# A change to a kernel

A Trainium2 kernel in raw Bass. Each change is traced through the code before it is run; then its result is given, and at the end why.

## The inputs

From the reference program:

~~~python
D_MODEL = 2048
BATCH = 1
SEQ = 256
DEPTH = 2
GRID_W = 64
CTX_LEN = 256
D_MLSTM = D_MODEL // 2
N_MLSTM_HEADS = 4
MLSTM_HEAD_DIM = D_MLSTM // N_MLSTM_HEADS
MLSTM_CHUNK = 64
QK_CONV = 3
N_DIR = 2
D_POOL = D_MODEL - D_MLSTM
POOL_WINDOWS = (2, 4, 8, 16)
N_POOL_GROUPS = len(POOL_WINDOWS)
POOL_GROUP_DIM = D_POOL // N_POOL_GROUPS
N_GATE = 2 * N_DIR * N_MLSTM_HEADS
N_IN_EVEN = 5 * D_MLSTM + N_GATE + 2 * D_POOL
EVEN_SPLITS = (D_MLSTM, 2 * D_MLSTM, 3 * D_MLSTM, 4 * D_MLSTM, 5 * D_MLSTM,
               5 * D_MLSTM + N_GATE, 5 * D_MLSTM + N_GATE + D_POOL)
D_SGU = D_MODEL
N_SGU_HEADS = 8
SGU_HEAD_DIM = D_SGU // N_SGU_HEADS
SGU_CHUNK = 128
N_IN_ODD = 3 * D_SGU
N_EVEN = (DEPTH + 1) // 2
N_ODD = DEPTH // 2
DEEPNORM_ALPHA = (2.0 * DEPTH) ** 0.25
DEEPNORM_BETA = (8.0 * DEPTH) ** -0.25
LN_EPS = 1e-5
DEPTH_2 = 1
N_MEM = 256
RET_HEADS = 8
RET_QK_DIM = 128
RET_V_DIM = 256
D_RET_QK = RET_HEADS * RET_QK_DIM
D_RET_V = RET_HEADS * RET_V_DIM
def setup_inputs(seed=0):
    out = dict(first_inputs(seed))
    for name, value in second_inputs(seed + 1).items():
        if name != "x":
            out[name + "_2"] = value
    return out
def setup_inputs(seed=0):
    import zlib
    import numpy as np
    out = dict(_drawn_inputs(seed))
    spreads = {}
    factors = {'ctx': 5.785,
     'c_ctx': 3.019,
     'ada_b': 4.972,
     'conv_qk': 4.685,
     'b_igate': 200.0,
     'b_fgate': 2.854,
     'mh_norm_g': 8.0,
     'pool_scale': 8.0,
     'sgu_ln_g': 8.0,
     'sgu_ln_b': 8.0,
     'b_sp': 7.042,
     'norm_mix_w_2': 7.474,
     'ret_gn_w_2': 8.0,
     'rnn_conv_b_2': 8.0,
     'rg_b_a_2': 38.954,
     'rg_b_x_2': 29.124,
     'norm_xa_w_2': 8.0,
     'norm_mem_w_2': 8.0,
     'norm_ffn_w_2': 19.94,
     'ffn_conv_b_2': 39.084,
     'final_norm_w_2': 20.14}
    for name, (base, spread) in spreads.items():
        noise = np.random.default_rng([zlib.crc32(name.encode()), seed]).standard_normal(out[name].shape)
        drawn = base * np.exp(spread * noise) if base else spread * noise
        out[name] = __import__('jax').numpy.asarray(drawn.astype(out[name].dtype))
    for name, factor in factors.items():
        out[name] = (out[name] * factor).astype(out[name].dtype)
    return out
~~~

## The kernel

This version passes the check below. Parts that the changes do not touch are left out, as marked.

~~~python
from contextlib import ExitStack
import numpy as np
import concourse.bass as bass
import concourse.mybir as mybir
F32 = mybir.dt.float32
F32R = mybir.dt.float32r
I32 = mybir.dt.int32
ALU = mybir.AluOpType
ACT = mybir.ActivationFunctionType
AX = mybir.AxisListType.X
P = 128
T = 256
# ... lines 13 to 26 left out
FC = FF // P
# ... lines 28 to 54 left out
class Stage:
    def __init__(self, name, weights, mode, iters, group_units=DC // KU, groups=2, ada=None, gate=False, act=1, dve=0, ready=0, first_unit=0):
# ... lines 57 to 71 left out
        if gate:
            at = self.kinds.index(("w", 0, 3, True)) + 1
            self.kinds[at:at] = [("x", 0, k, k == GATE_UNITS - 1) for k in range(GATE_UNITS)]
# ... lines 75 to 146 left out
for _s in STAGES:
    for _j in MOD_AT.get(_s.name, ()):
        MOD_PLACE[_s.name, _j] = len(MOD_PLACE)
assert len(MOD_PLACE) == 2 * MOD_CHUNKS
MOD_AHEAD = 5
CTX_AT = STAGE["mem_k"].n - 7
MOD_TURN = CTX_AT - 2
LAM_AT = 8
CTX_LOAD_AT = 84
MEM_SQUARE_AT = {2: 0, 5: 1, 8: 2, 11: 3}
MEM_SUM_AT = {7: 0, 10: 1, 13: 2, 15: 3}
MEM_ROOT_AT, MEM_SCALE_AT, MEM_TURN_AT, MEM_TAKE_AT = 16, 17, 22, 27
TURN_KEYS_AT = (6, 8)
CTX_ROWS_AT = 6
EXP_AT = 9
COLUMNS_AT = 11
LATE_KEYS_AT = 2
STATES_AT = 9
assert all(kind[0] == "w" for kind in STAGE["mem_k"].kinds[MOD_TURN - 1:])
KV_GROUP = {"mem_k": 0, "mem_va": 4, "mem_vb": 5}
MEM_AT = [12 + 2 * q for q in range(8)]
LN_AT = 3
# ... lines 169 to 177 stand in the diff
for _place, _n in MOD_PLACE.items():
    MOD_ISSUE.setdefault(_order[_order.index(_place) + MOD_AHEAD], []).append(_n)
SECTIONS = [
    ("cond", 0, 2, 2), ("mem_pair", 0, 4, 0), ("mem_norm", 2, 5, 1), ("mod", 1, 0, 1),
    ("ctx_gates", 3, 4, 3), ("first_keys", 0, 0, 4), ("lat_exp", 0, 1, 2), ("states", 8, 8, 4), ("lat_gates", 1, 1, 2),
    ("mlstm", 24, 16, 24), ("mh_norm", 2, 3, 2), ("pool", 4, 4, 0), ("ln0", 1, 1, 1), ("sgu_pair", 0, 8, 8),
    ("sgu_mix", 5, 2, 6), ("angles", 0, 1, 2), ("lam", 0, 1, 1), ("ln1", 1, 1, 1), ("mix_norm", 1, 5, 8), ("mix_pair", 0, 8, 8), ("retention", 20, 13, 10),
    ("rglru", 16, 36, 16), ("xa_norm", 1, 1, 0), ("attention", 12, 12, 8),
    ("ffn_norm", 1, 1, 0), ("final", 1, 1, 4),
]
BEFORE, AFTER = {}, {}
_c = dict(pe=0, act=0, dve=0)
for _name, *_n in SECTIONS:
    BEFORE[_name] = dict(_c)
    _c = {k: _c[k] + n for k, n in zip(("pe", "act", "dve"), _n)}
    AFTER[_name] = dict(_c)
SCORES_AT = 13
MASKED_AT = 15
class MlstmStep:
    scores = staticmethod(lambda r: r + 1 if r < 2 else 3 * r - 1)
    products = staticmethod(lambda r: 3 * r + 3 if r < 7 else 23)
    results = staticmethod(lambda r: 3 * r + 4 if r < 7 else 24)
# ... lines 200 to 209 left out
HEAD_STEP = {at: h for h, at in enumerate(HEAD_AT)}
# ... lines 211 to 222 left out
class Steps:
    def __init__(self, eng, own, sems):
        self.eng, self.own, self.sems, self.at, self.n = eng, own, sems, 0, 0
    def wait(self, **need):
        for k, n in need.items():
            self.eng.wait_ge(self.sems[k], BEFORE[SECTIONS[self.at][0]][k] + n)
    def done(self, instruction):
        instruction.then_inc(self.sems[self.own], 1)
        self.n += 1
    def end(self, name):
        assert SECTIONS[self.at][0] == name, (name, SECTIONS[self.at])
        before, after = BEFORE[name][self.own], AFTER[name][self.own]
        assert self.n == after - before, (name, self.own, self.n, after - before)
        self.n = 0
        self.at += 1
class Count:
    def __init__(self):
        self.v, self.i, self.step = 0, None, 0
    def add(self, n=1):
        self.v += n
        return self.at()
    def at(self):
        return self.v if self.i is None else self.i * self.step + self.v
def rounds(eng, n, *counts):
    before = [c.v for c, _ in counts]
# ... lines 248 to 263 left out
def build(nc, t):
    ctx = ExitStack()
    with ctx:
        at = [-(-nc.sbuf_base // 64) * 64]
        def place(name, shape, dt, offset):
            return nc.alloc_sbuf_tensor_at(name, shape, dt, offset=offset)
        def sb(name, shape, dt=F32):
            size = -(-int(np.prod(shape[1:])) * 4 // 32) * 32
            at[0] += size
            return place(name, shape, dt, at[0] - size)
# ... lines 274 to 278 left out
        a_pair_at = at[0]
        a_pair = sb("a_pair", [P, 2, DC, T], F32R)
        a_hi, a_lo = Half(a_pair, 0), Half(a_pair, 1)
        work = at[0]
        at[0] += 88 * 1024
        def wk(name, shape, offset, dt=F32):
            assert offset + int(np.prod(shape[1:])) * 4 <= 88 * 1024, name
            return place(name, shape, dt, work + offset)
# ... lines 287 to 339 left out
        soft = wk("soft", [P, 16], 84 * K)
        h_pair = place("h_pair", [P, 2, FC, T], F32R, a_pair_at)
        f_pair = wk("f_pair", [P, 2, DC, T], 56 * K, F32R)
        f_hi, f_lo = Half(f_pair, 0), Half(f_pair, 1)
        assert a_pair_at + 2 * FC * T * 4 == work + 56 * K
        h_hi, h_lo = Half(h_pair, 0), Half(h_pair, 1)
        y_out = wk("y_out", [P, DC, T], 56 * K)
        cond_wide_at = at[0]
        cond_wide = sb("cond_wide", [P, D])
        mod_raw = sb("mod_raw", [P, MOD_RING, KU * NCOL])
        mod_rows = place("mod_rows", [4, 32 * P], F32, cond_wide_at)
        assert at[0] - cond_wide_at >= 32 * P * 4
        mod_sums = sb("mod_sums", [P, MOD_CHUNKS, 2])
        prm = sb("prm", [P, N_PARAM])
        ident = sb("ident", [P, P])
        ones = sb("ones", [P, P])
        pick = sb("pick", [4, 4, P])
        mod = sb("mod", [P, 96, 2])
        buf_a = sb("buf_a", [P, 4, T])
        buf_b = sb("buf_b", [P, 4, T])
        buf_c = sb("buf_c", [P, 4, T])
        mean = sb("mean", [P, T])
        token_scale = place("token_scale", [P, T], F32, at[0] - T * 4)
# ... lines 363 to 368 stand in the diff
        stats = sb("stats", [P, 16, 6])
        moments = sb("moments", [P, 16, 2])
        tiny = sb("tiny", [P, 24])
        mem_scale = tiny[:, 22:24]
        lam = sb("lam", [P, 4, 16])
        lam_tmp = sb("lam_tmp", [P, 16])
        both_affine = sb("both_affine", [P, 2, 16])
        assert at[0] <= nc.sbuf_usable_end, (at[0], nc.sbuf_usable_end)
        acc = ctx.enter_context(nc.psum_tensor("acc", [P, 4, NCOL], F32))
        msc = ctx.enter_context(nc.psum_tensor("msc", [P, 4, NCOL], F32))
        def scaled_keys(r):
            return flat(keys_more if r % 4 >= 2 else buf_c)[:, (r % 2) * 2 * MLSTM_D:(r % 2 + 1) * 2 * MLSTM_D]
        def ratio(c, n=1):
            slab = ratio_first if c < DC // 2 else ratio_last
            return slab[:, c % (DC // 2):c % (DC // 2) + n, :].rearrange("p a b -> p (a b)")
        def flat(tile):
            return tile[:].rearrange("p a b -> p (a b)")
        def col(name, c):
            return prm[:, bass.ds(COL[name] + c, 1)]
        def bank(stage, g):
            return 2 * ((stage.g0 + g) % 2)
        def main_part(stage, g):
            return acc[:, bank(stage, g):bank(stage, g) + 2, 0:T]
# ... lines 392 to 410 left out
        pe_step, act_step, dve_step = sem("pe_step"), sem("act_step"), sem("dve_step")
# ... lines 412 to 422 left out
        def loaded(stage, j, i=0):
            place = ring_place(stage, j)
            return raw_landed[place % RING], i * (stage.n // RING * 16) + 16 * (place // RING + 1)
        @block.sync
        def _(sp):
# ... lines 428 to 456 left out
            def load(stage):
                for i in rounds(sp, stage.iters):
                    for j, (kind, g, k, _) in enumerate(stage.kinds):
# ... lines 460 to 484 left out
                        if kind == "w":
                            src, at_ = t[stage.weights], i * stage.n_w + (stage.first_unit + g * stage.group_units + k)
                        else:
                            src, at_ = t["w_gate"], k
                        landed, _ = loaded(stage, j)
                        nc.sync.dma_start(raw[:, ring_place(stage, j) % RING].rearrange("p a b -> p (a b)"),
                                          src[bass.ds(at_, 1), :, :].rearrange("a p n -> p (a n)")).then_inc(landed, 16)
# ... lines 492 to 516 left out
        def _(pe):
# ... lines 518 to 590 left out
            def column_sums(steps_of=(1, 2, 3, 4)):
                for q in range(4):
                    steps.wait(dve=steps_of[q])
                    mm = pe.matmul(msc[:, 0, 0:T], ones[:], buf_b[:, q, :], start=(q == 0), stop=(q == 3))
                steps.done(mm)
            def sums_of(stage, with_mean=False):
                for q in range(4):
                    pe.wait_ge(dve_done, DVE_DONE[stage] - STAGE[stage].dve * STAGE[stage].iters // 4 * (3 - q))
                    if with_mean:
                        pe.matmul(msc[:, 1, 0:T], ones[:], buf_c[:, q, :], start=(q == 0), stop=(q == 3))
                    mm = pe.matmul(msc[:, 0, 0:T], ones[:], buf_b[:, q, :], start=(q == 0), stop=(q == 3))
# ... lines 602 to 695 left out
            for r in range(8):
# ... lines 697 to 710 left out
                for tt in range(2):
                    seen = [j for j in range(2) if (j <= tt if d == 0 else j >= tt)]
                    for j in seen:
                        mm = pe.matmul(acc[:, tt, 0:VA], buf_c[:, first + j, tt * P:(tt + 1) * P], va[:, j, h, :],
# ... lines 715 to 778 left out
                        mm = pe.matmul(msc[:, h // 4, (h % 4) * P:(h % 4 + 1) * P], ones[:], w_sp[:, h, :],
                                       start=(h % 4 == 0), stop=True, skip_group_check=True)
                    steps.done(mm)
            run("sgu_v", b_pair, PAIR["mem_va"], batch=2, side=row_sums)
            def mix(j):
                if j not in MIX_AT:
                    return
                q = MIX_AT.index(j)
                steps.wait(dve=2 + q)
                for c in range(4):
                    for n in range(2):
                        mm = pe.matmul(two_chunks(2, c, n), sgu_tok[:, n, (4 * q + c) * P:(4 * q + c + 1) * P],
                                       w_sp[:, (4 * q + c) // 2, :], start=(c % 2 == 0 and n == 0), stop=True,
                                       skip_group_check=True)
                steps.done(mm)
            run("sgu_u", b_pair, PAIR["sgu"], side=mix)
            steps.end("sgu_mix")
            run("sgu_z", b_pair, PAIR["sgu"])
            run("odd_out", a_pair, PAIR["sgu"], batch=4)
            def second_norm(j):
                if j == LN_AT:
                    steps.end("angles")
                    steps.end("lam")
                    sums_of("odd_out", with_mean=True)
                    steps.end("ln1")
                if j == MIX_SUMS_AT:
                    column_sums((3, 5, 7, 8))
                    steps.end("mix_norm")
                    steps.end("mix_pair")
            run("mem_vb", b_pair, PAIR["mem_vb"], side=second_norm)
            run("ret_q", a_pair, PAIR["mem_vb"], batch=2)
            run("ret_k", a_pair, PAIR["mix"])
            def heads(first):
                def side(j):
                    h = HEAD_STEP.get(first + j)
                    if h is not None:
                        if h == 0:
                            pe.wait_ge(dve_done, DVE_DONE["ret_k"])
                        if h >= 2:
                            steps.wait(dve=1 + h - 2)
                        for k in range(2):
                            mm = pe.matmul(msc[:, h % 2, k * T:(k + 1) * T], kf[:, h, k * P:(k + 1) * P], qf[:, h, :],
                                           start=(k == 0), stop=True, skip_group_check=True)
                        steps.done(mm)
                    h = HEAD_STEP.get(first + j - 2)
                    if h is not None:
                        buf = buf_b if h % 2 == 0 else buf_c
                        pe.wait_ge(act_done, ACT_DONE["ret_k"] + h // 2 + 1)
                        steps.wait(dve=1 + h)
                        if h >= 2:
                            steps.wait(act=1 + h - 2)
                        cols = slice(h * RET_V, (h + 1) * RET_V)
                        out = msc[:, 2 + h % 2, :]
                        pe.matmul(out[:, 0:RET_V], buf[:, 0, 0:P], v_ret[:, 0, cols], start=True, stop=True,
                                  skip_group_check=True)
                        pe.matmul(out[:, RET_V:2 * RET_V], buf[:, 0, P:T], v_ret[:, 0, cols], start=False, stop=False,
                                  skip_group_check=True)
                        steps.done(pe.matmul(out[:, RET_V:2 * RET_V], buf[:, 1, P:T], v_ret[:, 1, cols],
# ... lines 837 to 925 left out
            for h in range(8):
                pe.wait_ge(dve_done, DVE_DONE["ffn_down"] - 2 * (7 - h))
                mm = pe.matmul(msc[:, 0, 0:T], ones[:], (buf_c if h % 2 else buf_b)[:, h // 2, :], start=(h == 0), stop=(h == 7))
            steps.done(mm)
            steps.end("final")
        def raw_of(stage, i, j):
# ... lines 932 to 935 left out
            place = ring_place(stage, j)
            return raw[:, place % RING], raw_landed[place % RING], i * (stage.n // RING * 16) + 16 * (place // RING + 1)
# ... lines 938 to 969 left out
        def _(act):
# ... lines 971 to 979 left out
            def ran(instruction):
                instruction.then_inc(act_done, 1)
                done.add()
# ... lines 983 to 987 left out
            def run(name, group, side=None, by_half=False):
# ... lines 989 to 992 left out
                def finish(i, g, n_used):
                    act.wait_ge(unit_used, n_used)
                    act.wait_ge(acc_free, i * stage.groups + (stage.g0 + g + 2))
                    if stage.mode == "T":
                        if dve.v:
                            act.wait_ge(dve_done, dve.at())
# ... lines 999 to 1006 left out
            both = flat(buf_a)
            def on_buffer(func, scale=1.0):
                def group(i, g):
                    nc.scalar.activation(both, both, func, scale=scale)
                    act.drain()
                    ran(act.nop())
                return group
            def on_slab(slab, func, scale=1.0):
                def group(i, g):
                    part_ = flat(slab)[:, bass.ds(i * (8 * T) + g * (4 * T), 4 * T)]
                    ran(nc.scalar.activation(part_, part_, func, scale=scale))
                return group
            def to_tokens(name, slab):
                def group(i, g):
                    first = bank(STAGE[name], g)
                    nc.scalar.copy(slab[:, :, bass.ds(i * (2 * NCOL) + g * NCOL, NCOL)],
                                   acc[:, first:first + 2, :]).then_inc(acc_free, 1)
                    act.drain()
                    ran(act.nop())
                return group
            def to_pair(hi, chunk=0, scale=1.0, func=None):
                def group(i, g):
                    if func:
                        on_buffer(func)(i, g)
                    def rest():
                        act.wait_ge(dve_done, dve.add())
                        ran(nc.scalar.activation(flat(hi)[:, bass.ds(chunk * T + i * (8 * T) + g * (4 * T), 4 * T)],
                                                 flat(buf_b), ACT.Copy, scale=scale))
# ... lines 1035 to 1051 left out
            def high_part(hi, q, name, after=None):
# ... lines 1053 to 1055 left out
                steps.done(nc.scalar.copy(hi[:, 2 * q:2 * q + 2, :], buf_a[:, 2 * (q % 2):2 * (q % 2) + 2, :]))
# ... lines 1057 to 1094 left out
            def store_keys(i, g):
# ... lines 1096 to 1098 left out
                ran(act.nop())
            def store_values(name):
                def group(i, g):
# ... lines 1102 to 1111 left out
                    ran(act.nop())
# ... lines 1113 to 1120 left out
            def conv_silu(dst, last_later=False):
                def group(i, g):
# ... lines 1123 to 1126 left out
                    def rest():
                        act.wait_ge(dve_done, dve.add())
                        ran(nc.scalar.activation(dst[:, 4 * g:4 * g + 4, :].rearrange("p a b -> p (a b)"), flat(buf_b),
# ... lines 1130 to 1132 left out
            def values(i, g):
# ... lines 1134 to 1138 left out
                ran(act.nop())
# ... lines 1140 to 1145 left out
            def last_keys(name):
                act.wait_ge(dve_done, DVE_DONE[name])
                nc.scalar.activation(kf[:, 4:8, :].rearrange("p a b -> p (a b)"), flat(buf_b), ACT.Silu).then_inc(act_done, 1)
# ... lines 1149 to 1216 left out
            nc.scalar.activation(qf[:, 4:8, :].rearrange("p a b -> p (a b)"), flat(buf_b), ACT.Silu).then_inc(act_done, 1)
# ... lines 1218 to 1223 left out
            def output_gate(i, g):
# ... lines 1225 to 1227 left out
                ran(act.nop())
# ... lines 1229 to 1261 left out
            def modulated(layer):
                def group(i, g):
                    act.wait_ge(mod_ready, 1 + layer)
                    for m in range(4):
                        nc.scalar.activation(buf_a[:, m, :], buf_a[:, m, :], ACT.Copy,
                                             scale=mod[:, bass.ds(i * 8 + (48 * layer + 32 + 4 * g + m), 1), 0])
                    act.drain()
                    ran(act.nop())
                return group
            def with_squares(group):
                def wrapped(i, g):
                    if group:
                        group(i, g)
                    def rest():
                        act.wait_ge(dve_done, dve.add())
                        ran(nc.scalar.activation(both, flat(x)[:, bass.ds(i * (8 * T) + g * (4 * T), 4 * T)], ACT.Square))
# ... lines 1278 to 1307 left out
            run("mem_va", store_values("mem_va"), side=sgu_chunks)
            run("sgu_v", to_tokens("sgu_v", sgu_tok), side=row_sums)
            def deviations(j):
                if j == 2:
                    steps.wait(dve=1)
                    steps.done(nc.scalar.activation(tiny[:, 0:2], moments[:, 0:2, 1], ACT.Sqrt, bias=tiny[:, 20:21]))
            run("sgu_u", with_dve(None), side=deviations)
            steps.end("sgu_mix")
            run("sgu_z", to_pair(a_hi, func=ACT.Silu))
            def second_memory(j):
                mem_again(b_hi, 3, "sgu_z")(j)
                if j == ANGLES_AT + 1:
                    steps.wait(dve=1)
                    nc.scalar.activation(angle[:, 2, :], angle[:, 1, :], ACT.Sin, scale=col("rot_sign", 0))
                    steps.done(nc.scalar.activation(angle[:, 3, :], angle[:, 1, :], ACT.Sin, scale=0.5))
                    steps.end("angles")
                if j == LAM_AT + 1:
                    steps.wait(dve=1)
                    steps.done(nc.scalar.activation(lam[:, 1, :], lam[:, 0, :], ACT.Exp, scale=-1.0))
                    steps.end("lam")
            run("odd_out", with_squares(modulated(1)), side=second_memory)
            def mix_chunks(j):
                if j == LN_AT:
                    layer_norm("ln1")
                q = SQUARES_AT.get(j)
                if q is not None:
                    steps.wait(dve=(1, 2, 4, 6)[q])
                    buf = buf_a if q % 2 == 0 else buf_c
                    for m in range(4):
                        c = 4 * q + m
                        mm = nc.scalar.activation(buf[:, m, :], x[:, c, :], ACT.Square, bias=col("post_ln_b", 16 + c),
                                                  scale=col("post_ln_g", 16 + c))
                    steps.done(mm)
                    act.drain()
                    for m in range(4):
                        affine(1, 4 * q + m)
                if j == MIX_SUMS_AT:
                    rms("mix_norm")
                high_part(a_hi, j - MIX_NORM_AT - 1, "mix_pair")
            run("mem_vb", store_values("mem_vb"), side=mix_chunks)
            def halves(slab, g):
                for a in range(2):
                    nc.scalar.copy(both[64 * a:64 * a + 64, :], flat(slab)[64 - 64 * a:128 - 64 * a, g * (4 * T):(g + 1) * (4 * T)])
                act.drain()
                ran(act.nop())
                dve.add()
            run("ret_q", lambda i, g: halves(qf, g))
            run("ret_k", lambda i, g: halves(kf, g))
            def heads(first):
                def side(j):
                    h = HEAD_STEP.get(first + j - 2)
                    if h is not None:
                        steps.wait(pe=2 * h + 2)
# ... lines 1361 to 1386 left out
            def rg_gates(first):
                def side(j):
# ... lines 1389 to 1396 left out
                    nc.scalar.activation(buf_b[:, c % 2, :], msc[:, c % 2, 0:T], ACT.Tanh, bias=lam[:, 1, c:c + 1], scale=0.5)
                    steps.done(nc.scalar.activation(buf_b[:, 2 + c % 2, :], msc[:, c % 2, T:2 * T], ACT.Tanh,
                                                    bias=lam[:, 2, c:c + 1], scale=0.5))
                    act.drain()
                    nc.scalar.activation(buf_c[:, c % 2, :], buf_b[:, c % 2, :], ACT.Tanh, bias=lam[:, 0, c:c + 1],
                                         scale=lam[:, 0, c:c + 1])
                    steps.done(nc.scalar.activation(rec_a[:, c, :], buf_b[:, c % 2, :], ACT.Exp, bias=lam[:, 3, c:c + 1],
# ... lines 1404 to 1413 left out
            def scaled_and_squares(hi, weight):
                def group(i, g):
                    def rest():
# ... lines 1417 to 1419 left out
                        ran(mm)
                        if g % 2:
                            ran(nc.scalar.activation(both, flat(x)[:, (g - 1) * (2 * T):(g + 1) * (2 * T)], ACT.Square))
# ... lines 1423 to 1453 left out
            def gate_and_value(first, i, g):
                half = g % 2
                dst = buf_b if g < 2 else buf_c
                act.wait_ge(dve_done, dve.add())
                for m in range(2 * half, 2 * half + 2):
                    at_ = FC * (g // 2) + 4 * first + m
                    mm = nc.scalar.activation(dst[:, m, :], buf_a[:, m, :], ACT.Identity, bias=prm[:, bass.ds(i * 4 + (COL["ffn_conv_b"] + at_), 1)],
                                              scale=prm[:, bass.ds(i * 4 + (COL["ffn_conv_w"] + 4 * FC + at_), 1)])
                ran(mm)
                def rest():
                    act.wait_ge(dve_done, dve.add())
                    part = flat(dst)[:, half * (2 * T):(half + 1) * (2 * T)]
                    if g < 2:
                        ran(nc.scalar.activation(part, part, ACT.Silu))
                    else:
                        ran(nc.scalar.copy(flat(h_hi)[:, bass.ds(i * (4 * T) + (first * (4 * T) + half * (2 * T)), 2 * T)], part))
# ... lines 1470 to 1472 left out
            def squares_and_weighted(i, g):
                def rest():
# ... lines 1475 to 1477 left out
                    ran(nc.scalar.activation(both[:, part], flat(x)[:, first * T:(first + 2) * T], ACT.Square))
# ... lines 1479 to 1482 left out
            def weighted(first):
                for c in range(first, first + 2):
                    mm = nc.scalar.activation(y_out[:, c, :], x[:, c, :], ACT.Copy, scale=col("final_norm", c))
                ran(mm)
# ... lines 1487 to 1517 left out
        def _(dve):
# ... lines 1519 to 1545 left out
            def ran(instruction):
                instruction.then_inc(dve_done, 1)
                done.add()
# ... lines 1549 to 1562 left out
            def run(name, group, between=None, side=None, dest=None, scale=None, by_half=False):
                stage = STAGE[name]
                def finish(i, g, n_used):
# ... lines 1566 to 1573 left out
                    out = dest(i, g) if dest else buf_a[:, 2 * (g % 2):2 * (g % 2) + 2, :]
# ... lines 1575 to 1577 left out
                    def whole():
                        dve.drain()
                        if scale:
                            mm = vec.tensor_tensor(out, out, bcast(scale, 2), ALU.mult)
                            if g % 2 or by_half:
                                ran(mm)
# ... lines 1584 to 1599 left out
            def in_slab(slab):
                return lambda i, g: slab[:, bass.ds(i * 8 + 2 * g, 2), :]
            def finished(i, g):
                ran(dve.drain())
# ... lines 1604 to 1617 left out
            def pair_step(hi, lo, make, q, name, before=None):
                if 2 <= q < 10:
                    p = q - 2
                    steps.wait(act=p + 1)
                    vec.tensor_tensor(lo[:, 2 * p:2 * p + 2, :], buf_a[:, 2 * (p % 2):2 * (p % 2) + 2, :],
                                      hi[:, 2 * p:2 * p + 2, :].bitcast(F32), ALU.subtract).then_inc(pair_ready, 1)
                if 0 <= q < 8:
# ... lines 1625 to 1627 left out
                    for c in range(2):
                        mm = make(buf_a[:, 2 * (q % 2) + c, :], 2 * q + c)
# ... lines 1630 to 1670 left out
            def low(hi, lo, q):
                vec.tensor_tensor(lo[:, 2 * q:2 * q + 2, :], buf_a[:, 2 * (q % 2):2 * (q % 2) + 2, :],
# ... lines 1673 to 1735 left out
            def modulated(q, slab, which, n):
                for c in range(2 * q, 2 * q + 2):
                    vec.tensor_scalar(buf_a[:, 2 * (q % 2) + c % 2, :], slab[:, c, :], mod[:, 16 + c, which:which + 1],
# ... lines 1739 to 1749 left out
            def conv3(first):
                def weight(tap, m):
                    return col("conv_qk", 16 * tap + first + m)
                for m in range(4):
                    vec.tensor_scalar(buf_b[:, m, :], buf_a[:, m, :], weight(1, m), None, ALU.mult)
                dve.drain()
                for m in range(4):
                    vec.scalar_tensor_tensor(buf_b[:, m, 1:T], buf_a[:, m, 0:T - 1], weight(0, m), buf_b[:, m, 1:T],
                                             ALU.mult, ALU.add)
                dve.drain()
                for m in range(4):
                    mm = vec.scalar_tensor_tensor(buf_b[:, m, 0:T - 1], buf_a[:, m, 1:T], weight(2, m),
                                                  buf_b[:, m, 0:T - 1], ALU.mult, ALU.add)
                return mm
            def conv_qk(first):
                def group(i, g):
                    if act_at.v:
                        dve.wait_ge(act_done, act_at.at())
                    ran(conv3(first + 4 * g))
# ... lines 1769 to 1777 left out
            def ctx_rows():
                dve.wait_ge(gate_rows, 1)
                decays()
                vec.tensor_reduce(small[:, 0:2], rows[:, 4:6, :], AX, ALU.max)
# ... lines 1782 to 1850 left out
            def weighted(r):
                steps.wait(act=MlstmStep.exps(r))
                first = 2 * (r % 2)
                steps.done(vec.scalar_tensor_tensor(buf_c[:, first:first + 2, :].rearrange("p a b -> p (a b)"),
# ... lines 1855 to 1895 left out
            def output_gate(i, g):
                wait_act()
                part = h_tok[:, :, g * NCOL:(g + 1) * NCOL]
                ran(vec.scalar_tensor_tensor(part, buf_a[:].rearrange("p (a b) t -> p a (b t)", a=2), 1.0, part,
# ... lines 1900 to 1913 left out
                    dve.drain()
                    for n in range(8):
                        part = h_tok[:, n // 4, (n % 4) * MLSTM_D:(n % 4 + 1) * MLSTM_D]
                        mm = vec.tensor_scalar(part, part, moments[:, n, 0:1], tiny[:, 8 + n:9 + n], ALU.subtract, ALU.mult)
                    steps.done(mm)
            run("pool_u", none(), side=normalise_mlstm)
            steps.end("mh_norm")
            def gate_to_pair(factor, hi, lo, chunk=0):
                def group(i, g):
                    wait_act()
                    at_ = i * (8 * T) + g * (4 * T)
                    ran(vec.tensor_tensor(flat(buf_b), flat(buf_a), flat(factor)[:, bass.ds(at_, 4 * T)], ALU.mult))
                    def rest():
                        wait_act()
                        at_ = chunk * T + i * (8 * T) + g * (4 * T)
                        vec.tensor_tensor(flat(lo)[:, bass.ds(at_, 4 * T)], flat(buf_b),
                                          flat(hi)[:, bass.ds(at_, 4 * T)].bitcast(F32),
                                          ALU.subtract).then_inc(pair_ready, 1)
                    return rest
                return group
            dve.wait_ge(act_step, AFTER["mh_norm"]["act"])
            run("mlstm_z", gate_to_pair(h_feat, b_hi, b_lo))
# ... lines 1936 to 1941 stand in the diff
                        wait_act()
                    part = flat(x)[:, bass.ds(i * (8 * T) + g * (4 * T), 4 * T)]
                    ran(vec.scalar_tensor_tensor(part, part, scale, flat(buf_a), ALU.mult, ALU.add))
                    def rest():
# ... lines 1946 to 1956 stand in the diff
                steps.wait(pe=1)
                vec.tensor_scalar(mean[:], msc[:, 1, 0:T], 1.0 / D, None, ALU.mult)
                dve.drain()
                vec.tensor_tensor(rstd[:], mean[:], mean[:], ALU.mult)
                dve.drain()
                steps.done(vec.scalar_tensor_tensor(spare[:], msc[:, 0, 0:T], 1.0 / D, rstd[:], ALU.mult, ALU.subtract))
                steps.wait(act=1)
                vec.reciprocal(rstd[:], rstd[:])
                steps.end(name)
            def normalised(c, n):
                part = x[:, c:c + n, :]
                vec.tensor_tensor(part, part, bcast(mean, n), ALU.subtract)
                dve.drain()
                mm = vec.tensor_tensor(part, part, bcast(rstd, n), ALU.mult)
                dve.drain()
                return mm
            def mem_again(hi, lo, n, j):
                if j - 1 not in MEM_AT:
                    return
                q = MEM_AT.index(j - 1)
                dve.wait_ge(chunks_high, 8 * n + q + 1)
                for c in range(2 * q, 2 * q + 2):
# ... lines 1979 to 2010 left out
            def normalise_and_mix(j):
# ... lines 2012 to 2029 left out
                if j in MIX_AT:
                    q = MIX_AT.index(j)
                    for c in range(4):
                        h = (4 * q + c) // 2
                        vec.scalar_tensor_tensor(buf_c[:, c, 0:P], row_sum[:, h, :], col("sgu_ln_b", 4 * q + c),
# ... lines 2035 to 2037 left out
                    for c in range(4):
                        mm = vec.scalar_tensor_tensor(
                            sgu_s[:, 4 * q + c, :].rearrange("p (n t) -> p n t", n=2),
                            msc[:, 2 + c // 2, (c % 2) * T:(c % 2 + 1) * T].rearrange("p (n t) -> p n t", n=2),
                            col("sgu_ln_g", 4 * q + c), buf_c[:, c, 0:P].unsqueeze(1).to_broadcast([P, 2, P]),
# ... lines 2043 to 2045 left out
            def times_slab(i, g):
                part = flat(sgu_s)[:, bass.ds(i * (8 * T) + g * (4 * T), 4 * T)]
                ran(vec.tensor_tensor(part, part, flat(buf_a), ALU.mult))
# ... lines 2049 to 2065 left out
                    dve.drain()
                for part in TWO_PI_PARTS:
                    vec.scalar_tensor_tensor(ang, pos, -part, ang, ALU.mult, ALU.add)
                    dve.drain()
                steps.done(vec.tensor_scalar(ang, ang, PI_BELOW, -PI_BELOW, ALU.min, ALU.max))
            def make_cos():
                steps.wait(act=1)
                vec.tensor_tensor(cos, angle[:, 3, :], angle[:, 3, :], ALU.mult)
                dve.drain()
                steps.done(vec.tensor_scalar(cos, cos, -2.0, 1.0, ALU.mult, ALU.add))
                dve.drain()
                steps.end("angles")
            def second_memory(j):
                mem_again(b_hi, b_lo, 3, j)
                if j == ANGLES_AT:
                    make_angles()
                if j == ANGLES_AT + 2:
                    make_cos()
                if j == LAM_AT:
                    set_lam(0)
                if j == LAM_AT + 2:
                    set_lam(1)
            run("odd_out", residual(ALPHA, with_mean=True), side=second_memory)
# ... lines 2089 to 2095 stand in the diff
                    dve.drain()
                if j in QUARTERS_AT:
                    quarter_sums(QUARTERS_AT[j])
                if j in NORMALISE_AT:
                    steps.done(normalised(4 * NORMALISE_AT[j], 4))
                if j == MIX_NORM_AT:
                    reciprocal_of_root(5)
                    steps.end("mix_norm")
                pair_step(a_hi, a_lo, rms_of(x, "norm_mix"), j - MIX_NORM_AT, "mix_pair")
            run("mem_vb", none(), side=mix_chunks)
            def rotated(slab):
                def group(i, g):
                    wait_act()
                    part = slab[:, 4 * g:4 * g + 4, :]
                    vec.tensor_tensor(part, part, cos.unsqueeze(1).to_broadcast([P, 4, T]), ALU.mult)
                    vec.tensor_tensor(buf_b[:], buf_a[:], sin.unsqueeze(1).to_broadcast([P, 4, T]), ALU.mult)
                    dve.drain()
                    ran(vec.tensor_tensor(part, part, buf_b[:], ALU.add))
                return group
            run("ret_q", rotated(qf), dest=in_slab(qf))
            run("ret_k", rotated(kf), dest=in_slab(kf))
            def heads(first):
                def side(j):
                    h = HEAD_STEP.get(first + j)
                    if h is not None:
                        if h == 0:
                            dve.wait_ge(ret_in, 32)
                        buf = buf_b if h % 2 == 0 else buf_c
                        steps.wait(pe=2 * h + 1)
                        vec.scalar_tensor_tensor(buf[:, 0, :], msc[:, h % 2, 0:T], RET_QK ** -0.5, decay[:, h, :],
                                                 ALU.mult, ALU.mult)
                        steps.done(vec.scalar_tensor_tensor(buf[:, 1, P:T], msc[:, h % 2, T + P:2 * T], RET_QK ** -0.5,
# ... lines 2128 to 2154 left out
            def conv4(i, g):
                def weight(tap, m):
                    return prm[:, bass.ds(i * 8 + (COL["rnn_conv_w"] + 16 * tap + 4 * g + m), 1)]
                def part(m, start):
                    return flat(xr)[:, bass.ds(i * (8 * T) + ((4 * g + m) * T + start), T - start)]
                for m in range(4):
                    vec.tensor_scalar(part(m, 0), buf_a[:, m, :], weight(3, m),
                                      prm[:, bass.ds(i * 8 + (COL["rnn_conv_b"] + 4 * g + m), 1)], ALU.mult, ALU.add)
                for shift in (1, 2, 3):
                    dve.drain()
                    for m in range(4):
                        mm = vec.scalar_tensor_tensor(part(m, shift), buf_a[:, m, 0:T - shift], weight(3 - shift, m),
                                                      part(m, shift), ALU.mult, ALU.add)
                ran(mm)
# ... lines 2169 to 2173 left out
            def merge_first(i, g):
                wait_act()
                part = flat(merged)[:, bass.ds(i * (8 * T) + g * (4 * T), 4 * T)]
                ran(vec.scalar_tensor_tensor(part, flat(buf_a), 1.0, part, ALU.add, ALU.mult))
            def rg_chunk(c):
                steps.wait(act=rg_act_step(c, 2))
                vec.scalar_tensor_tensor(xr[:, c, :], buf_b[:, 2 + c % 2, :], 1.0, xr[:, c, :], ALU.add, ALU.mult)
                vec.tensor_scalar(buf_c[:, 2, :], buf_c[:, c % 2, :], 1.0, None, ALU.add)
                dve.drain()
                vec.reciprocal(buf_c[:, 3, :], buf_c[:, 2, :])
                dve.drain()
                steps.done(vec.tensor_tensor(ratio(c), buf_c[:, c % 2, :], buf_c[:, 3, :], ALU.mult))
# ... lines 2186 to 2209 left out
            def merge_second(i, g):
                at_ = i * (8 * T) + g * (4 * T)
                vec.scalar_tensor_tensor(flat(buf_b), flat(sig_b)[:, bass.ds(at_, 4 * T)], 1.0, flat(buf_a), ALU.add, ALU.mult)
                dve.drain()
                ran(vec.tensor_tensor(flat(buf_b), flat(buf_b), flat(merged)[:, bass.ds(at_, 4 * T)], ALU.add))
                def rest():
                    wait_act()
                    vec.scalar_tensor_tensor(flat(a_lo)[:, bass.ds(at_, 4 * T)], flat(buf_b), 0.5,
                                             flat(a_hi)[:, bass.ds(at_, 4 * T)].bitcast(F32), ALU.mult,
                                             ALU.subtract).then_inc(pair_ready, 1)
                return rest
            run("rnn_proj", merge_second)
            def residual_and_low(hi, lo, weight):
                def group(i, g):
                    part = flat(x)[:, g * (2 * T):(g + 1) * (2 * T)]
                    ran(vec.tensor_tensor(part, part, flat(buf_a)[:, g % 2 * (2 * T):(g % 2 + 1) * (2 * T)], ALU.add))
                    def rest():
                        dve.drain()
                        wait_act()
                        for c in range(2 * g, 2 * g + 2):
                            mm = vec.scalar_tensor_tensor(lo[:, c, :], x[:, c, :], col(weight, c), hi[:, c, :].bitcast(F32),
                                                          ALU.mult, ALU.subtract)
# ... lines 2232 to 2238 stand in the diff
            def attention(first):
                def side(j):
                    h, step = head_at(first + j)
                    if step == 0:
                        steps.wait(pe=3 * h + 1)
                        vec.tensor_reduce(soft[:, 0:2], msc[:, 0, :].rearrange("p (a b) -> p a b", a=2), AX, ALU.max)
                        dve.drain()
                        steps.done(vec.tensor_scalar(soft[:, 2:4], soft[:, 0:2], -(XA_D ** -0.5), None, ALU.mult))
                        steps.wait(act=3 * h + 1)
                        vec.reciprocal(soft[:, 6:8], soft[:, 4:6])
                        dve.drain()
                        for tt in range(2):
                            mm = vec.tensor_scalar(prob[:, tt, :], prob[:, tt, :], soft[:, 6 + tt:7 + tt], None, ALU.mult)
                        steps.done(mm)
                    if step == 2:
                        steps.wait(act=3 * h + 3)
                        vec.tensor_tensor(a_lo[:, 4 * h:4 * h + 4, :].rearrange("p a b -> p (a b)"),
                                          msc[:, 2:4, :].rearrange("p a b -> p (a b)"),
                                          a_hi[:, 4 * h:4 * h + 4, :].bitcast(F32).rearrange("p a b -> p (a b)"),
                                          ALU.subtract).then_inc(pair_ready, 1)
                        if h == XA_H - 1:
                            steps.end("attention")
# ... lines 2261 to 2264 left out
            def gate_and_value(first, i, g):
                half = g % 2
                wait_act()
                dst = buf_b if g < 2 else buf_c
                for shift in (1, 2):
                    if shift == 2:
                        dve.drain()
                    for m in range(2 * half, 2 * half + 2):
                        at_ = 2 * FC * (2 - shift) + FC * (g // 2) + 4 * first + m
                        vec.scalar_tensor_tensor(dst[:, m, shift:T], buf_a[:, m, 0:T - shift],
                                                 prm[:, bass.ds(i * 4 + (COL["ffn_conv_w"] + at_), 1)],
                                                 dst[:, m, shift:T], ALU.mult, ALU.add)
                dve.drain()
                part = slice(half * (2 * T), (half + 1) * (2 * T))
                if g < 2:
                    ran(dve.drain())
                    return wait_act
                ran(vec.tensor_tensor(flat(buf_c)[:, part], flat(buf_c)[:, part], flat(buf_b)[:, part], ALU.mult))
                def rest():
                    wait_act()
                    at_ = i * (4 * T) + (first * (4 * T) + half * (2 * T))
                    low = vec.tensor_tensor(flat(h_lo)[:, bass.ds(at_, 2 * T)], flat(buf_c)[:, part],
                                            flat(h_hi)[:, bass.ds(at_, 2 * T)].bitcast(F32), ALU.subtract)
                    if half:
                        low.then_inc(pair_ready, 1)
                return rest
            run("ffn_first", lambda i, g: gate_and_value(0, i, g), side=token_reciprocal("ffn_norm"), scale=token_scale,
                by_half=True)
            run("ffn_up", lambda i, g: gate_and_value(1, i, g), scale=token_scale, by_half=True)
            def residual_by_half(i, g):
                first = 8 * i + 2 * g
                part = flat(x)[:, first * T:(first + 2) * T]
                half = slice(g % 2 * (2 * T), (g % 2 + 1) * (2 * T))
                ran(vec.tensor_tensor(part, part, flat(buf_a)[:, half], ALU.add))
# ... lines 2299 to 2306 stand in the diff
            reciprocal_of_root(1)
            dve.wait_ge(act_done, ACT_DONE["ffn_down"])
            for q in range(4):
                part = y_out[:, 4 * q:4 * q + 4, :]
                steps.done(vec.tensor_tensor(part, part, bcast(rstd, 4), ALU.mult))
            steps.end("final")
def units(w):
    k, n = w.shape
    w = w.reshape(k // (KU * P), KU, P, n // NCOL, NCOL).transpose(3, 0, 2, 1, 4)
    return np.ascontiguousarray(w).reshape(-1, P, UNIT)
def laid(name, w):
    return (units_f if MODE_OF[name] == "F" else units)(w)
def units_f(w):
    k, n = w.shape
    w = w.reshape(k // (2 * KU * P), 2 * KU, P, 2 * n // NCOL, NCOL // 2).transpose(3, 0, 2, 1, 4)
    return np.ascontiguousarray(w).reshape(-1, P, UNIT)
def chunks(a):
    return np.ascontiguousarray(a.reshape(a.shape[0], -1, P).transpose(2, 1, 0))
def columns_of(v):
    return v.reshape(-1, P).T
def spread_heads(a):
    out = np.zeros((a.shape[0], 4, 32), a.dtype)
    out[:, :, :4] = a.reshape(a.shape[0], 4, 4)
# ... lines 2330 to 2348 left out
    half = RET_QK // 2
# ... lines 2350 to 2392 left out
    for name, first in (("w_sgu_u", 0), ("w_sgu_v", D), ("w_sgu_z", 2 * D)):
# ... lines 2394 to 2398 left out
    first = 0
# ... lines 2400 to 2426 left out
~~~

## The check

Each version is built for the chip and then run in the instruction-level simulator with its race detector on. The run must end, and the outputs must be finite and agree with the reference within bounds. A version can fail by a data race, a semaphore race, a deadlock, NaN or inf, wrong values, a read of memory that it has not written, or a refusal by the build. The simulator fills memory that was never written with NaN and refuses most reads of bytes that still belong to an earlier tile.

## Change 1, to the kernel above

~~~diff
--- before.py
+++ after.py
@@ -169,9 +169,9 @@
 ROW_SUM_AT = 20
 MIX_SUMS_AT = 13
 MIX_NORM_AT = 14
-NORMALISE_AT = {4: 0, 5: 1, 7: 2, 9: 3}
-SQUARES_AT = {5: 0, 6: 1, 8: 2, 10: 3}
-QUARTERS_AT = {6: 0, 8: 1, 10: 2, 11: 3}
+NORMALISE_AT = {4: 0, 5: 1, 7: 2, 8: 3}
+SQUARES_AT = {5: 0, 6: 1, 8: 2, 9: 3}
+QUARTERS_AT = {6: 0, 7: 1, 9: 2, 10: 3}
 ANGLES_AT = 4
 MOD_ISSUE = {}
 _order = [(_s.name, _j) for _s in STAGES for _j in range(_s.n if _s.iters == 1 else 0)]
@@ -363,6 +363,7 @@
         rstd = sb("rstd", [P, T])
         spare = sb("spare", [P, T])
         halves_b = place("halves_b", [P, 2, T], F32, at[0] - 2 * T * 4)
+        two_sums = place("two_sums", [P, 2, T], F32, at[0] - 4 * T * 4)
         rg_w = place("rg_w", [P, DC, 2, P], F32, cond_wide_at)
         ratio_last = place("ratio_last", [P, DC // 2, T], F32, cond_wide_at)
         assert (D + MOD_RING * KU * NCOL) * 4 >= DC * 2 * P * 4 and ratio_last.shape[1] * T == DC * P
@@ -1936,6 +1937,10 @@
             steps.end("pool")
             dve.wait_ge(act_step, AFTER["pool"]["act"])
             run("pool_z", gate_to_pair(pool_y, b_hi, b_lo, chunk=8))
+            def four_sums(out, four, two):
+                vec.tensor_tensor(two, four[:, 0:2, :], four[:, 2:4, :], ALU.add)
+                dve.drain()
+                return vec.tensor_tensor(out, two[:, 0, :], two[:, 1, :], ALU.add)
             def residual(scale, with_mean=False):
                 def group(i, g):
                     if with_mean:
@@ -1946,11 +1951,9 @@
                         at_ = i * (2 * T) + g * T
                         if with_mean:
                             dve.drain()
-                            vec.tensor_reduce(flat(buf_c)[:, bass.ds(at_, T)], part.rearrange("p (c t) -> p t c", t=T), AX,
-                                              ALU.add)
+                            four_sums(flat(buf_c)[:, bass.ds(at_, T)], part.rearrange("p (c t) -> p c t", t=T), two_sums[:])
                         wait_act()
-                        ran(vec.tensor_reduce(flat(buf_b)[:, bass.ds(at_, T)], buf_a[:].rearrange("p c t -> p t c"), AX,
-                                              ALU.add))
+                        ran(four_sums(flat(buf_b)[:, bass.ds(at_, T)], buf_a[:], buf_a[:, 0:2, :]))
                     return rest
                 return group
             def layer_norm(name):
@@ -2089,7 +2092,7 @@
             def quarter_sums(q):
                 steps.wait(act=q + 1)
                 buf = buf_a if q % 2 == 0 else buf_c
-                steps.done(vec.tensor_reduce(buf_b[:, q, :], buf[:].rearrange("p c t -> p t c"), AX, ALU.add))
+                steps.done(four_sums(buf_b[:, q, :], buf[:], buf[:, 0:2, :]))
             def mix_chunks(j):
                 if j == LN_AT:
                     layer_norm("ln1")
@@ -2232,7 +2235,7 @@
                         mm.then_inc(pair_ready, 1)
                         if g % 2:
                             wait_act()
-                            ran(vec.tensor_reduce(buf_b[:, g // 2, :], buf_a[:].rearrange("p c t -> p t c"), AX, ALU.add))
+                            ran(four_sums(buf_b[:, g // 2, :], buf_a[:], buf_a[:, 0:2, :]))
                     return rest
                 return group
             run("mix_out", residual_and_low(b_hi, b_lo, "norm_xa"), by_half=True)
@@ -2299,8 +2302,8 @@
                 def rest():
                     wait_act()
                     sums = buf_c if g % 2 else buf_b
-                    ran(vec.tensor_reduce(sums[:, first // 4, :], flat(buf_a)[:, half].rearrange("p (c t) -> p t c", t=T), AX,
-                                          ALU.add))
+                    two = flat(buf_a)[:, half]
+                    ran(vec.tensor_tensor(sums[:, first // 4, :], two[:, 0:T], two[:, T:2 * T], ALU.add))
                     act_at.add()
                 return rest
             run("ffn_down", residual_by_half, by_half=True)
~~~

### Trace

1. The diff, hunk by hunk.
 - Schedule constants: `NORMALISE_AT` key 9 becomes 8, `SQUARES_AT` key 10 becomes 9, `QUARTERS_AT` keys 8, 10, 11 become 7, 9, 10. All act during `mem_vb`, on buf_a, buf_b, buf_c, x.
 - New SBUF alias `two_sums` [P, 2, T] at `at[0] - 4 * T * 4`.
 - New helper `four_sums`: add, drain, add.
 - `residual`: the reductions into buf_c (from x) and buf_b (from buf_a) become `four_sums`.
 - `quarter_sums`: the reduction of buf_a/buf_c into `buf_b[:, q, :]`.
 - `residual_and_low`: the reduction into `buf_b[:, g // 2, :]`.
 - `ffn_down` rest: one `tensor_tensor` of two halves.

2. Where does `two_sums` lie? The allocations before it run `buf_c`, `mean`, `rstd`, `spare`, each of the last three T*4 = 1024 bytes, a multiple of 32. `token_scale` is placed at `at[0] - T * 4` right after `mean`, so it is mean. `place` does not advance `at[0]`. `halves_b` at -2 KiB is rstd and spare. `two_sums` at -4 KiB covers 4096 bytes back from the end of spare but is only 2048 bytes long: the last 1 KiB of buf_c, that is `buf_c[:, 3, :]`, then mean. No space is added.

3. Does that alias destroy column 3 of buf_c while it is live? In `residual`, `at_ = i * (2 * T) + g * T` fills buf_c slots 0, 1, 2, 3 in order. Trip (0,0): two_sums writes slot 3 and mean, the result goes to slot 0. Middle trip (0,2): result to slot 2, slot 3 scratch. Last trip (0,3): `out` is slot 3, exactly `two[:, 0, :]`. The second instruction is out = two[0] + two[1] with out equal to in0, an elementwise in-place add with the same pattern, each element read before its own write. Slot 3 is final only there, so no earlier sum is lost.

4. Does the PE read slot 3 too early or while it is scratch? `sums_of` waits `dve_done` at `DVE_DONE[stage] - STAGE[stage].dve * STAGE[stage].iters // 4 * (3 - q)`, then reads `buf_c[:, q, :]`. For q = 3 the wait is the full count, after the last `ran(four_sums(buf_b...))`. The buf_c result is the instruction before the drain-and-add of buf_b; the last buf_b add follows a `dve.drain()` inside `four_sums`, so the buf_c write is complete when the increment fires. For q = 0..2 the PE reads slots 0..2, not touched by later scratch writes. The `sums_of` call itself comes in the next stage's side.

5. Is mean live during residual? Layer 0 mean is consumed by `normalised` in ln0, before `odd_out`; layer 1's mean is written by `layer_norm` after the sums. `residual(with_mean=True)` also appears for `odd_out`; the use for the first layer is in the omitted lines, yet mean is produced only from its sums. During `odd_out`, the side steps are `mem_again`, angles and lam. `ang`, `cos` come from `angle`, and `lam` is its own tensor. `mem_again(b_hi, b_lo, 3, j)` reads a memory scale; that is `mem_scale = tiny[:, 22:24]` or a left-out operand whose lines cannot be seen. The rstd and spare bytes are outside two_sums. Another reader of mean is `token_scale`, used for the ffn stages, written later. Other buf_c use during `odd_out`: the sgu mix wrote `buf_c[:, c, 0:P]` in `sgu_u`, earlier on the same engine.

6. Ordering around `two_sums` on the Vector queue: in rest, `dve.drain()` precedes the first call when with_mean, so `part` is complete. Inside, a drain separates the two adds. Then `wait_act()`, then the buf_b call writes `buf_a[:, 0:2, :]`. The next trip's first write of two_sums must not overtake the previous read; the Vector queue is strict FIFO, and a drain from the buf_b call stands between.

7. In-place on buf_a: `two = four[:, 0:2, :]`, output equals in0, in1 is slots 2 and 3. Elementwise, same pattern, fine. But buf_a now gains a write where there was a read. Who reads buf_a after? ACT writes its Squares into `both` = flat(buf_a), `ran`, and DVE waits `wait_act()`. The next writer of buf_a within the stage is the stage's evacuation (`out = ... buf_a[:, 2*(g%2)...]` on DVE). The increment is on the second add, which follows a drain of the first, so both are finished when dve_done rises. Same queue for DVE writers; the increment count per reduction is unchanged at one.

8. Is the Square reading x while DVE changes it? `rest` of ACT waits the `ran` of the x update; the reduction of part only reads x. That is unchanged.

9. `four_sums` on x: `part` is flat [P, 4T], rearranged "p (c t) -> p c t", slices [:,0:2,:]; two_sums[:] is [P,2,T]. Out is [P,T], `two[:, 0, :]` is [P,T]. With `buf_a[:, 0:2, :]` as two, `two[:, 0, :]` slices an AP again; APs support indexing, as in `out[:, 0:RET_V]` on a sliced `msc`. Dtypes are all F32, SBUF, start partition 0. Legal. The `bass.ds` offset on x stays. The residual buf_b output is buf_b, disjoint from its inputs.

10. Schedule at `mem_vb`. Per j, order on DVE in `mix_chunks`: layer_norm at 3, quarter, normalise, mix at 14. ACT's `mix_chunks` waits `steps.wait(dve=(1, 2, 4, 6)[q])`. The DVE mix_norm sequence of done: old: j=4 N0(1), 5 N1(2), 6 Q0(3), 7 N2(4), 8 Q1(5), 9 N3(6), 10 Q2(7), 11 Q3(8). New: 4 N0(1), 5 N1(2), 6 Q0(3), 7: Q1 then N2, since the quarter test is printed first; 8 N3; 9 Q2; 10 Q3. So the counts are Q1 = 4, N2 = 5, N3 = 6, Q2 = 7, Q3 = 8.

11. What do the waits by number expect? ACT q=2 waits dve=4: meant for N2, as count 4. Now count 4 is Q1, and N2 is 5. The Square of q=2 reads `x[:, 8..11, :]`, which N2 writes. With wait 4 met by Q1, ACT may read x chunks 8..11 before N2 has normalised them. PE: `column_sums((3, 5, 7, 8))` expects Q1 at 5, and now gets it at 4, which is still satisfied at 5. Q0 at 3, Q2 at 7, Q3 at 8 hold.

12. Does something else order N2 before ACT's q=2? ACT at j=8 in the side of `mem_vb`; DVE's N2 is at j=7. If the side is called on both engines per weight unit, coupling could exist through per-unit increments. ACT rounds raw units to hi and DVE makes lo from them, in the raw path; ACT's side at j does not obviously wait for DVE's work at j-1. The ACT side's only printed wait is dve=4. A raw-ring wait could bind ACT to DVE only by RING units. ACT also writes buf_a for q=2, which needs Q0 (3), held. After the squares, ACT runs `affine(1, 4*q + m)` in place on the same x chunks, so x[8..11] gets written by ACT while N2 subtracts and multiplies: a conflicting pair.

13. Does the printed order of statements in `mix_chunks` allow otherwise? The lines shown are `if j in QUARTERS_AT: quarter_sums(...)` then `if j in NORMALISE_AT: steps.done(normalised(...))`. At j=7 both fire, in that order. N3 at j=8 is count 6, ACT q=3 at j=9 waits 6, which holds. So only q=2 is off.

14. Remaining sites. `residual_and_low`: `wait_act()` then four_sums in place on buf_a; it runs only on odd g, after both halves' x adds consumed buf_a. ACT's Square overwrote it earlier under the same handshake. `ffn_down`: `two` is a [P, 2T] half, adding [0:T] and [T:2T] reproduces the sum. Both close.

15. Weighing. The alias of two_sums, the first suspicion, closes by slot 3 being written last. The certain defect is numbering: ACT's third wait of 4 is now reached by Q1 instead of N2, leaving N2's writes of x chunks 8..11 unordered with ACT's Square and affine. Race detection is by ordering, so it is met before wrong values would be compared. Forecast: data race on x.

Verdict before the run: it fails with a data race (chance of passing: 7 in 100).

### Result

The version failed with a data race.

~~~text
RaceCondition: Single-core race (core 0)
READ(x_52) without proper synchronization with prior op WRITE(x_52) which is DVE instruction #1147, but this READ is only synchronized with DVE instructions through #1146.
Prior Instruction I-24245 : DVE TensorTensor out=[dt.float32@x_52_set+2048:[[4096, 128], [1, 1024]]] in=[dt.float32@x_52_set+2048:[[4096, 128], [1, 1024]], dt.float32@mean_118_set:[[256, 128], [0, 4], [1, 256]]] op=AluOpType.subtract 
Current Instruction I-19222 : ACT Activation wait:S[dve_step]>=68 out=[dt.float32@buf_a_115_set:[[1024, 128], [1, 256]]] in=[dt.float32@x_52_set+2048:[[4096, 128], [1, 256]], dt.float32@prm_110_set+152:[[835, 128], [1, 1]], dt.float32@prm_110_set+120:[[835, 128], [1, 1]], 0] func=ActivationFunctionType.Square 
~~~

## Trying a fix

Step 11 found this. `S[dve_step]>=68` is 64 before `mix_norm` plus 4, now Q1. The subtract of N2 at `x_52_set+2048`, chunk 8, is DVE #1147, past the covered #1146. ACT must wait for 5; the PE's tuple holds the same stale number, harmlessly, for Q1.

~~~diff
--- before.py
+++ after.py
@@ -804,5 +804,5 @@
                     steps.end("ln1")
                 if j == MIX_SUMS_AT:
-                    column_sums((3, 5, 7, 8))
+                    column_sums((3, 4, 7, 8))
                     steps.end("mix_norm")
                     steps.end("mix_pair")
@@ -1333,5 +1333,5 @@
                 q = SQUARES_AT.get(j)
                 if q is not None:
-                    steps.wait(dve=(1, 2, 4, 6)[q])
+                    steps.wait(dve=(1, 2, 5, 6)[q])
                     buf = buf_a if q % 2 == 0 else buf_c
                     for m in range(4):
~~~

Count 5 comes after N2's second multiply and drain, so the third Square and `affine` follow the normalising of chunks 8 to 11. N2 at 7 needs nothing from ACT's step at 8, so no cycle arises. The PE's 4 is Q1's last add into `buf_b[:, 1, :]`. Totals stay at 8. The remaining risk is a hidden fault in the `two_sums` alias with `mean` or in the in-place adds, which the printed handshakes seem to cover. Chance of passing: 88 in 100.

The patched version passed the check.

The pass confirms the recount and leaves no fault that the check reports; the patched version was not run on a chip. The `5` cures the race and keeps the new schedule. The PE's `4` drops a needless wait for N2 and was not tested alone. The forecast's "N2's second multiply and drain" is wrong: `normalised` has one multiply, `steps.done` hangs the increment on it, and the last drain follows it. Its "the same stale number" is wrong too: the PE's stale number was 5, the old count of Q1, and ScalarE's was 4, the old count of N2.

## Why change 1 failed

A wait for a count whose increment is on a compute instruction covers the producer's compute up to that count, whatever step the number was meant for. `Steps.done` gives each count to the next step issued, and in the Vector engine's `mix_chunks` the quarter test stands before the normalise test. Before the change no slot held both, and normalise 2 in slot 7 came before quarter sum 1 in slot 8, so ScalarE's third literal, 4, named normalise 2. The change put both in slot 7, where the quarter sum takes count 4 and normalise 2 takes 5.

A chip could be harmed too: the Trainium skill's architecture page says engines run in parallel and synchronize only through semaphores, so ScalarE could square values not yet normalised, and `affine`, whose body is left out, may write the same chunks during the Vector engine's updates. That outcome is not run.

The trace in hindsight. The forecast was right, and steps 10 and 11 decided it. Step 12 rested on left-out lines for the raw path and for any per-unit coupling; the first result settles that nothing there orders normalise 2 before the Square. The `two_sums` alias, suspected in steps 2 to 6 and closed, stayed in the patched version, which passed, so the check finds no fault in it there; no run tested it on its own.

To carry over. When a schedule change moves steps that signal one shared counter, recount the order in which the producer signals, including two steps in the same slot, and check every consumer's literal wait value against the steps whose data it needs and the steps whose reads or writes must come before its own writes.
